# A change to a kernel

A Trainium2 kernel in raw Bass. Each change is traced through the code before it is run; then its result is given, and at the end why.

## The inputs

From the reference program:

~~~python
D_MODEL = 1024
BATCH = 1
SEQ = 256
DEPTH = 2
CTX_LEN = 256
GRID_W = 64
HEAD_DIM = 64
ROPE_THETA = 10000.0
Q_BLOCK = 128
A_HEADS = 8
A_KV_HEADS = 2
W_HEADS = 8
W_KV_HEADS = 2
WINDOW = 128
SSM_HEADS = 16
SSM_HEAD_DIM = 64
SSM_INNER = SSM_HEADS * SSM_HEAD_DIM
SSM_GROUPS = 2
SSM_STATE = 128
SSM_CONV = 3
SSM_CONV_CH = SSM_INNER + 2 * SSM_GROUPS * SSM_STATE
SSM_CHUNK = 128
N_BRANCH = 3
IN_SPLITS = (A_HEADS * HEAD_DIM, A_KV_HEADS * HEAD_DIM, A_KV_HEADS * HEAD_DIM,
             W_HEADS * HEAD_DIM, W_KV_HEADS * HEAD_DIM, W_KV_HEADS * HEAD_DIM,
             SSM_INNER, SSM_CONV_CH, 2 * SSM_HEADS, N_BRANCH * D_MODEL)
IN_PROJ_WIDTH = sum(IN_SPLITS)
N_EXPERTS = 64
TOP_K = 8
N_EXPERT_GROUPS = 8
TOPK_GROUPS = 4
D_EXPERT = 256
D_SHARED = 256
ROUTED_SCALE = 2.5
MOE_BLOCK = 128
EPS = 1e-6
kernel_name = 'hybrid_gqa_ssd_swa_moe_dit'
~~~

The reference program's inputs, by name, type and shape:

~~~text
x: float32 [1, 256, 1024]
c: float32 [1, 1024]
ctx: float32 [1, 256, 1024]
c_ctx: float32 [1024]
w_ada: float32 [2, 1024, 6144]
b_ada: float32 [2, 6144]
g_mix_pre: float32 [2, 1024]
g_mix_post: float32 [2, 1024]
g_ffn_pre: float32 [2, 1024]
g_ffn_post: float32 [2, 1024]
w_in: float32 [2, 1024, 7200]
g_q_a: float32 [2, 64]
g_k_a: float32 [2, 64]
sink_w: float32 [2, 8]
ssm_conv_w: float32 [2, 3, 1536]
ssm_conv_b: float32 [2, 1536]
ssm_dt_bias: float32 [2, 2, 16]
ssm_a_log: float32 [2, 2, 16]
ssm_d: float32 [2, 16]
ssm_norm: float32 [2, 1024]
w_br_a: float32 [2, 512, 1024]
w_br_w: float32 [2, 512, 1024]
w_br_s: float32 [2, 1024, 1024]
w_out: float32 [2, 1024, 1024]
w_router: float32 [2, 1024, 64]
b_router: float32 [2, 64]
we_gate: float32 [2, 64, 1024, 256]
we_up: float32 [2, 64, 1024, 256]
we_down: float32 [2, 64, 256, 1024]
ws_gate: float32 [2, 1024, 256]
ws_up: float32 [2, 1024, 256]
ws_down: float32 [2, 256, 1024]
~~~

## The kernel

This version passes the check below. Parts that the changes do not touch are left out, as marked.

~~~python
import numpy as np
from contextlib import ExitStack
import concourse.bass as bass
from concourse import mybir
F32 = mybir.dt.float32
ALU = mybir.AluOpType
ACT = mybir.ActivationFunctionType
AX = mybir.AxisListType
P = 128
D = 1024
KD = D // P
DEPTH = 2
LAT_TILES, CTX_TILES = 2, 2
TILES = LAT_TILES + CTX_TILES
TOK = TILES * P
SEG = LAT_TILES * P
HD = 64
HEADS, KV = 8, 2
# ... lines 19 to 22 left out
N_EXP, D_EXP = 64, 256
EPS = 1e-6
NEG = -1.0e30
SCALE = HD ** -0.5
ROUTED_SCALE = 2.5
TOP_K = 8
# ... lines 29 to 32 left out
HALF = P // 2
STATIC = 4
SINGLES = ((0, 34), (4, 8))
# ... lines 36 to 43 left out
XSTEPS = 11
X0 = 3
# ... lines 46 to 56 stand in the diff
C_ID, C_UT, C_LT, C_NA, C_NB, C_COS, C_SIN, C_TRI8, C_IOTA, C_TOKV, C_KROW, C_KCOL, C_THR, C_EID, C_COL, C_ONE, C_MOD, C_QUARTER, C_END = (
# ... lines 58 to 83 stand in the diff
    a, b = SINGLES[l]
    if l == 0:
# ... lines 86 to 88 left out
    return sum(slot in slots and b == 0 for _, slots, b in moe_steps(l)) + (slot == 2)
def constants():
# ... lines 91 to 117 left out
    half = HD // 2
# ... lines 119 to 128 left out
def ring_jobs():
    jobs, ends = [], [0]
# ... lines 131 to 147 left out
def build(nc, a, cst_d, out):
    jobs, ring_ends = ring_jobs()
    job_at = {j: i for i, j in enumerate(jobs)}
    out_tiles = [TILES, LAT_TILES]
    before = BEFORE
    ctx = ExitStack()
    with ctx:
        top = [nc.sbuf_base + 31 & ~31]
        def at(name, shape, offset, dt=F32):
            return nc.alloc_sbuf_tensor_at(name, shape, dt, offset=offset)
        def region(nbytes):
            o = top[0]
            top[0] += nbytes + 31 & ~31
            return o
        sems = {}
        def instance(name):
# ... lines 164 to 171 left out
            if stem[:-1].endswith("norm"):
                both = before[stem[:-1]]
                return stem[:-1], (both if l == "_1" else 0) + (both // 2 if stem[-1] == "1" else 0)
            return stem, before[stem] if l == "_1" else 0
        def sem(name):
            name = instance(name)[0]
            if name not in sems:
                sems[name] = ctx.enter_context(nc.semaphore(name))
            return sems[name]
        def stage(name, value):
            return sem(name), value + instance(name)[1]
        x = at("x", [P, TILES, D], region(TILES * D * 4))
        r_ring = region(RING * KD * NCH * 4)
        ring = at("ring", [P, RING, KD, NCH], r_ring)
        r_qT = region(10 * TOK * 4)
        bcc = at("bcc", [P, 4, TOK], region(4 * TOK * 4))
# ... lines 188 to 195 stand in the diff
        mT = at("mT", [P, KD, TOK], r_bc)
        cst = at("cst", [P, C_END], region(C_END * 4))
        r_qk = region(TILES * 1536 * 4)
# ... lines 199 to 208 left out
        xp = [at(f"xp{i}", [P, 2, SEG + 2], r_qT + i * XPB) for i in range(2)]
        cacc = at("cacc", [P, 2, TOK], r_qT + 2 * XPB)
        cu = at("cu", [P, 2, TOK], r_qT + 2 * XPB + 2 * TOK * 4)
        r_mod = r_qT + KD * TOK * 4
# ... lines 213 to 218 stand in the diff
        r_xs = region(TILES * SI * 4)
        xs = at("xs", [P, TILES, SI], r_xs)
        ysT = at("ysT", [P, KD, TOK], r_bc)
# ... lines 222 to 240 left out
        hgT = at("hgT", [P, 2, 2, P], r_t + 2 * D_EXP * 4)
# ... lines 242 to 269 left out
        dsk = at("dsk", [P, SH], region(64))
        brt = at("brt", [P, N_EXP], region(256))
        crow = at("crow", [4 * CONV_T + KD, P], region(512))
        ccol = at("ccol", [P, 4 * CONV_T + KD], region((4 * CONV_T + KD) * 4))
# ... lines 274 to 283 stand in the diff
        tsbq = at("tsbq", [N_EXP, QUARTERS, QUARTERS, P // QUARTERS], r_mvf)
# ... lines 285 to 289 left out
        place = at("place", [P, 2], region(32))
        stat = at("stat", [P, 8, 64], region(8 * 64 * 4))
        cT = at("cT", [P, 16], region(64))
        r_crw = region(512)
# ... lines 294 to 299 stand in the diff
        he_d = nc.dram_tensor("h_extra", (TOK, ROW - D), F32, kind="Internal").ap()
        modp_d = nc.dram_tensor("modulation_products", (2 * DEPTH, QUADS, 3, 2, D), F32, kind="Internal").ap()
        mod_d = nc.dram_tensor("modulation", (2 * DEPTH, 6 * D), F32, kind="Internal").ap()
        y_d = nc.dram_tensor("routed_rows", (TOK * TOP_K, D), F32, kind="Internal").ap()
        ident = cst[:, C_ID:C_ID + P]
# ... lines 305 to 311 left out
        wgu = [sem(f"gate_up_loaded{i}_0") for i in range(EXP_SLOTS)]
        wdn = [sem(f"down_loaded{i}_0") for i in range(EXP_SLOTS)]
# ... lines 314 to 316 left out
            return comb[b], stage(f"comb{b}_{l}", 16 * (u // ROW_SLOTS[l] + 1))
# ... lines 318 to 330 stand in the diff
            return mcol[:, s * KD + k:s * KD + k + 1]
        def normed_rows(t):
            return (hn if t < 2 else hn_late)[:, t % 2, :]
        def list_column(l, i):
            ranks, _, b = moe_steps(l)[i]
            alone, pairs, late = list_places(l)
# ... lines 337 to 345 left out
        def quarter_column(i):
            ranks, _, b = moe_steps(0)[i]
# ... lines 348 to 401 left out
        def ring_source(j):
            l, kind, n = jobs[j]
            rows = lambda w, c: w[:, c:c + NCH].rearrange("(k p) n -> p k n", p=P)
            if kind in ("ada0", "ada1"):
                return rows(a["w_ada"][l], (3 * D if kind == "ada1" else 0) + n * NCH)
            if kind in ("xbc", "qkv", "z", "gate"):
                base = {"xbc": COL_XBC, "qkv": COL_QKV, "z": COL_Z, "gate": COL_GATE}[kind]
                return rows(a["w_in"][l], base + n * NCH)
            if kind == "br" and n < 4:
                w = a[("w_br_a", "w_br_w")[n // 2]][l][:, (n % 2) * NCH:(n % 2 + 1) * NCH]
                return [(slice(g * HD, (g + 1) * HD), w[g * GQ * HD:(g + 1) * GQ * HD, :].rearrange("(h d) n -> d h n", d=HD)) for g in range(KV)]
# ... lines 413 to 418 stand in the diff
            j = job_at[(l, kind, n)]
# ... lines 420 to 427 left out
            def mark(self, ins, s=None):
                s = s if s is not None else self.own
                self.n[s.name] = self.n.get(s.name, 0) + 1
                ins.then_inc(s, 1)
            def run(self, ins, s=None):
                s = s if s is not None else self.own
                self.mark(ins, s)
                self.eng.wait_ge(s, self.n[s.name])
        block = ctx.enter_context(nc.Block())
        @block.sync
        def _(sp):
            def load_ring(j):
                if j >= RING:
                    sp.wait_ge(*last_use(j - RING))
                src = ring_source(j)
# ... lines 443 to 449 stand in the diff
            def load_down(slot, wd):
                load_weight(slot, 2, wd, D, wdn[slot])
            def expert(l, e):
                return [a[n][l, bass.ds(e, 1)].rearrange("o r n -> (o r) n") for n in ("we_gate", "we_up", "we_down")]
            sp.dma_start(cst[:, :], cst_d[:, 0:C_END]).then_inc(cond, 16)
            sp.dma_start(crw[0:8, :], a["c"].rearrange("o (k p) -> (o k) p", p=P)).then_inc(cond, 16)
            sp.dma_start(crw[8:16, :], a["c_ctx"].rearrange("(k p) -> k p", p=P)).then_inc(cond, 16)
            sp.dma_start(x[:, 0:LAT_TILES, :], a["x"][0].rearrange("(t p) d -> p t d", p=P)).then_inc(sem("x_loaded"), 16)
# ... lines 458 to 465 stand in the diff
                sp.wait_ge(sem("mod_written"), 16 * sets_before(l + 1))
                load_gate_up(2, a["ws_gate"][l], a["ws_up"][l])
                load_down(2, a["ws_down"][l])
                for j in range(ring_ends[l + 1] - RING, ring_ends[l + 1]):
                    sp.wait_ge(*last_use(j))
                steps = moe_steps(l)
                user = {}
                for i, (ranks, slots, block_) in enumerate(steps):
# ... lines 474 to 476 left out
                    if i == (STATIC, STATIC // 2)[l]:
                        sp.wait_ge(*stage(f"order_ready_{l}", 1))
                    ids = [r if r < STATIC else sp.value_load(xl[0:1, ORDER + r:ORDER + r + 1], min_val=0, max_val=N_EXP - 1) for r in ranks]
                    ws = [expert(l, e) for e in ids]
# ... lines 481 to 487 stand in the diff
                        if s in user:
# ... lines 489 to 496 stand in the diff
                n = sp.value_load(xl[0:1, X_COUNT:X_COUNT + 1], min_val=0, max_val=MAX_EXTRA[l])
                if l + 1 < DEPTH:
                    sp.wait_ge(*stage(f"mm_down_{l}", max(user[0], user[1]) + 1))
                    for j in range(ring_ends[l + 1], ring_ends[l + 1] + RING):
                        load_ring(j)
                sp.wait_ge(*stage(f"mm_down_{l}", len(steps)))
                with sp.Fori(0, extra_groups(l)) as o:
                    with sp.If(o * XG < n):
                        with sp.Fori(0, XG) as k:
                            j = o * XG + k
                            with sp.If(j < n):
                                e = sp.value_load(xl[0:1, bass.ds(j + X_EXPERT, 1)], min_val=0, max_val=N_EXP - 1)
                                sp.wait_ge(sem(f"x_step_{l}"), j * XSTEPS + (X0 - XSTEPS + 9))
                                for i, w in enumerate(expert(l, e)):
                                    load_weight(2, i, w, D if i == 2 else D_EXP, sem(f"x_weights_{l}"))
                                sp.wait_ge(sem(f"x_step_{l}"), j * XSTEPS + (X0 + 9))
                                sp.sem_inc(sem("sync_passed"), 1)
            sp.wait_ge(phase, 2 * len(PHASES))
            sp.dma_start(out[0].rearrange("(t p) d -> p t d", p=P), x[:, 0:LAT_TILES, :]).then_inc(sem("out_written"), 16)
            sp.wait_ge(sem("out_written"), 16)
        @block.gpsimd
        def _(pool):
            def rows(dst, src):
                pool.dma_start(dst, src).then_inc(param, 16)
            def dispatch(l):
                nt = out_tiles[l]
                def write_rows(t):
                    pool.wait_ge(*stage(f"hn_norm1_{l}", t + 1))
                    pool.dma_start((h_d if l else hq_d)[t * P:(t + 1) * P, 0:D], normed_rows(t)).then_inc(sem(f"h_written{t % 2}_{l}"), 16)
# ... lines 526 to 531 stand in the diff
                for i in range(XG_SLOTS):
                    nc.gpsimd.memset(xg[i][:, :], 0.0).then_inc(sem(f"rows_zeroed_{l}"), 1)
# ... lines 534 to 538 left out
                steps = moe_steps(l)
# ... lines 540 to 565 left out
                    gather(i)
                for i in range(len(steps)):
# ... lines 568 to 575 stand in the diff
                pool.wait_ge(*stage(f"list_ready_{l}", 1))
# ... lines 577 to 606 left out
            def mod_params(m):
                l, half = m // 2, m % 2
                if m:
                    pool.wait_ge(sem("mod_written"), 16 * m)
                pool.wait_ge(sem("mod_cleared"), m + 1)
                for s in range(2):
                    for v_ in range(3):
                        r = v_ * 16 + s * 8
                        pool.dma_start(mbias[r:r + 8, :], a["b_ada"][l, (half * 3 + v_) * D:(half * 3 + v_ + 1) * D].rearrange("(r p) -> r p", p=P))\
                            .then_inc(sem("mod_params"), 16)
                    for i, n in enumerate((("g_mix_pre", "g_mix_post"), ("g_ffn_pre", "g_ffn_post"))[half]):
                        r = 16 * (i + 1) + s * 8
                        pool.dma_start(mgain[r:r + 8, :], a[n][l].rearrange("(r p) -> r p", p=P)).then_inc(sem("mod_params"), 16)
            def mod_sums(m, chunks, rows):
                for n in chunks:
# ... lines 622 to 634 stand in the diff
                lo, hi = (0, 4 * D) if part == 0 else (4 * D, 6 * D)
                dst = bc1 if part == 0 else bc[:, 2:3]
                pool.dma_start(dst.rearrange("p v s n -> p (v s n)"), mod_d[m, lo:hi].partition_broadcast(P))\
                    .then_inc(sem(("mod_loaded", "gate_loaded")[part]), 16)
            def layer_params(l):
# ... lines 640 to 645 left out
                rows(brt[:, :], a["b_router"][l].partition_broadcast(P))
                rows(wdt[:, :, :], a["w_in"][l][:, COL_DT:COL_DT + 32].rearrange("(k p) n -> p k n", p=P))
            def norm_weight(l):
                rows(crow[48:56, :], a["ssm_norm"][l].rearrange("(k p) -> k p", p=P))
# ... lines 650 to 656 stand in the diff
                    mod_load(2 * l, 1)
                pool.wait_ge(phase, phase_start(l, "inproj"))
                for h in range(HEADS + KV):
# ... lines 660 to 666 stand in the diff
                pool.wait_ge(phase, phase_start(l, "attn"))
# ... lines 668 to 680 left out
        def _(pe):
            def mms(o, pairs, start=True, stop=True):
                for i, (lt, rh) in enumerate(pairs):
                    last = nc.tensor.matmul(o, lt, rh, start=start and i == 0, stop=stop and i == len(pairs) - 1)
                return last
# ... lines 686 to 690 left out
            nc.tensor.transpose(ps[:, 0, 0:16], crw[:, :], cst[0:16, C_ID:C_ID + 16]).then_inc(sem("mm_cond"), 1)
            pe.wait_ge(sem("cond_silu"), 2)
            pe.wait_ge(sem("banks_cleared"), 1)
            for l in range(DEPTH):
                nt = out_tiles[l]
                def mod_chunk(m, n):
                    w, ready = chunk(m // 2, f"ada{m % 2}", n)
                    pe.wait_ge(*ready)
                    bank = 7 - n % 2 if m == 0 else 7
                    done = 6 * m + n - (1 if m == 0 else 0)
                    if done > 0:
                        pe.wait_ge(sem("ev_mod"), done)
                    for k in range(KD):
                        j = k % QUADS
                        last = nc.tensor.matmul(ps[j * QCOLS:j * QCOLS + 2, bank, :], cT[:, k::8], w[:, k, :], start=k < QUADS, stop=k >= KD - QUADS)
                    last.then_inc(sem("mm_ada"), 1)
                def param_columns(l):
# ... lines 708 to 716 stand in the diff
                    for b in range(2):
                        u = 2 * t + b
                        if u >= 2:
                            pe.wait_ge(*stage(f"ev_{kind}_{l}", u - 1))
# ... lines 721 to 731 stand in the diff
                    if ct >= 2:
# ... lines 733 to 771 left out
                        pe.wait_ge(sem("ev_mod"), 6)
# ... lines 773 to 797 left out
                def scores(u):
# ... lines 799 to 803 left out
                    for g in range(KV):
                        part = slice(g * HD, (g + 1) * HD)
# ... lines 806 to 882 left out
                def outputs(u):
                    t, g = u // SG, u % SG
                    pe.wait_ge(*stage(f"masked_{l}", u + 1))
                    for p in range(4):
                        for i in range(2):
                            for h in (2 * p, 2 * p + 1):
                                c = (g * 8 + h) * HD
                                rows_, w = ((xs[:, t, c:c + HD], pup), (xdb[:, u % 2, h * HD:(h + 1) * HD], pex))[i]
# ... lines 891 to 918 left out
                for bn in range(6):
                    b, n = bn // 2, bn % 2
# ... lines 921 to 927 stand in the diff
                    pe.wait_ge(*g_ready)
# ... lines 929 to 931 left out
                    for t in range(nt):
                        if u >= 2:
                            pe.wait_ge(*stage(f"gated_{l}", u - 1))
                        mms(ps[:, u % 2, :], [(hT[:, k, t * P:(t + 1) * P], wg[:, k, :]) for k in range(KD)]).then_inc(sem(f"mm_gate_{l}"), 1)
# ... lines 936 to 1030 left out
                steps = moe_steps(l)
# ... lines 1032 to 1037 left out
                def gate_up(par, slots, bank=2, ks=range(KD)):
                    w = P // len(slots)
                    for k in ks:
# ... lines 1041 to 1047 stand in the diff
                    for n in range(2):
# ... lines 1049 to 1055 stand in the diff
                    for k in blocks:
                        m = nc.tensor.transpose(ps[:, k // 4, k % 4 * P:(k % 4 + 1) * P], xg[i % XG_SLOTS][:, k:D:KD], ident)
# ... lines 1058 to 1066 left out
                def do_gu(i):
# ... lines 1068 to 1073 left out
                    gate_up(i % 2, steps[i][1]).then_inc(sem(f"mm_gu_{l}"), 1)
# ... lines 1075 to 1154 left out
                for t in range(nt):
                    if t:
                        pe.wait_ge(*stage(f"combined_{l}", 3 * t))
                    for j in range(2):
                        rows_, landed = row_piece(l, t, 2 * j)
# ... lines 1160 to 1171 left out
        def _(act):
# ... lines 1173 to 1177 left out
            nc_a.activation(cT[:, :], cT[:, :], ACT.Copy).then_inc(sem("cond_silu"), 1)
            act.sem_inc(sem("cond_silu"), 1)
            for l in range(DEPTH):
                nt = out_tiles[l]
                def end():
                    act.wait_ge(do.own, do.n.get(do.own.name, 0))
# ... lines 1184 to 1192 stand in the diff
                def norm_squares(half, t, l=l):
                    if half:
                        act.wait_ge(*stage(f"xup_out_{l}", t + 1))
                    elif l:
                        act.wait_ge(*stage(f"xup_post_{l - 1}", t + 1))
                    do.run(nc_a.activation((junk_out if half else junk_in)[:, :], x[:, t, :], ACT.Square, accum_out=stat[:, 0, 16 + t:17 + t]), sem(f"sq_norm{half}_{l}"))
                def norm_root(half, t, l=l):
                    act.wait_ge(*stage(f"inv_norm{half}_{l}", t + 1))
                    do.run(nc_a.activation(stat[:, 2, 16 + t:17 + t], stat[:, 1, 16 + t:17 + t], ACT.Sqrt), sem(f"rstd_norm{half}_{l}"))
                def norm_turned(half, t, l=l):
                    for b in range(2):
                        u = 2 * t + b
                        act.wait_ge(*stage(f"mm_norm{half}_{l}", u + 1))
                        if half == 0 and l:
                            s = 0 if t < LAT_TILES else 1
                            for i in range(4):
                                k = 4 * b + i
                                ins = nc_a.activation(hT[:, k, t * P:(t + 1) * P], ps[:, u % 2, i * P:(i + 1) * P], ACT.Identity,
                                                      scale=scale_column(s, k), bias=shift_column(s, k))
                                do.mark(ins, sem(f"ev_norm0_{l}") if i == 3 else None)
                            continue
                        do.run(nc_a.activation(hT[:, 4 * b:4 * b + 4, t * P:(t + 1) * P],
                                               ps[:, (2 if half else 0) + u % 2, :].rearrange("p (k n) -> p k n", n=P), ACT.Copy), sem(f"ev_norm{half}_{l}"))
# ... lines 1216 to 1218 left out
                def post_tile(name, t, src, junk_):
                    if name == "post":
                        act.wait_ge(*stage(f"combined_{l}", 3 * (t + 1)))
                    do.run(nc_a.activation(junk_[:, :], src[:, t, :], ACT.Square, accum_out=stat[:, 0, t:t + 1]), sem(f"sq_{name}_{l}"))
                    act.wait_ge(*stage(f"inv_{name}_{l}", t + 1))
                    do.run(nc_a.activation(stat[:, 2, t:t + 1], stat[:, 1, t:t + 1], ACT.Sqrt), sem(f"rstd_{name}_{l}"))
                if l == 0:
# ... lines 1226 to 1241 stand in the diff
                for ct in range(CONV_T + 1):
                    if l == 0 and ct in (8, CONV_T):
                        mod_evac(0, 4 if ct == 8 else 5)
# ... lines 1245 to 1258 left out
                def evac_qT(t):
                    nonlocal e
                    for ty in range(2):
                        for part in range(2):
                            if part == 0 and not has_q(l, t):
                                continue
                            if l == 0 and e == 0:
                                act.wait_ge(sem("mod_written"), 16)
# ... lines 1267 to 1295 left out
                for i in range(len(units) + 1):
                    if i < len(units):
# ... lines 1298 to 1303 left out
                        for g in range(KV):
                            do.mark(nc_a.activation(pr[:, 2 * (i % 2) + g, 0:n], ps[:, 2 * (i % 2) + g, 0:n], ACT.Exp, bias=stat[:, 3, col + g:col + g + 1],
                                                    scale=SCALE, accum_out=stat[:, 4, col + g:col + g + 1]), sem(f"prob_{l}"))
# ... lines 1307 to 1340 left out
                for u in range(nt * SG):
# ... lines 1342 to 1344 left out
                    two = ps[:, 1 + 2 * (u % 2):3 + 2 * (u % 2), :].rearrange("p a (h n) -> p (a h) n", n=P)
# ... lines 1346 to 1418 left out
                steps = moe_steps(l)
# ... lines 1420 to 1457 left out
                act.wait_ge(*stage(f"ev_ya_{l}", len(steps)))
# ... lines 1459 to 1475 left out
        def _(dve):
            do = Steps(dve, sem("dve_order"))
# ... lines 1478 to 1480 left out
            for l in range(DEPTH):
# ... lines 1482 to 1489 stand in the diff
                    do.run(v.tensor_tensor(mparts[r, 0, :], mparts[r, 0, :], mgain[r, :], ALU.mult), sem("mod_done"))
                def clear_gains():
                    do.run(v.memset(mgain[:, :], 1.0), sem("mod_cleared"))
# ... lines 1493 to 1501 left out
                def norm_inverse(half, t, l=l):
                    dve.wait_ge(*stage(f"sq_norm{half}_{l}", t + 1))
                    inverse_of(16 + t, D, sem(f"inv_norm{half}_{l}"))
                def norm_rows(half, t, l=l):
                    s, row = 0 if t < LAT_TILES else 1, normed_rows(t)
                    dve.wait_ge(*stage(f"rstd_norm{half}_{l}", t + 1))
                    if half == 0:
                        do.run(v.tensor_scalar(row, x[:, t, :], stat[:, 2, 16 + t:17 + t], None, ALU.mult), sem(f"hn_norm0_{l}"))
                        return
                    dve.wait_ge(sem("mod_loaded"), 16 * (l + 1))
# ... lines 1512 to 1520 stand in the diff
                    inverse_of(t, D, sem(f"inv_{name}_{l}"))
                    dve.wait_ge(*stage(f"rstd_{name}_{l}", t + 1))
                    dve.wait_ge(sem("gate_loaded"), 16 * (2 * l + 1 + (name == "post")))
                    do.run(v.scalar_tensor_tensor(tmp[:, :], src[:, t, :], stat[:, 2, t:t + 1], bc[:, 2, s, :], ALU.mult, ALU.mult))
                    do.run(v.tensor_tensor(x[:, t, :], x[:, t, :], tmp[:, :], ALU.add), sem(f"xup_{name}_{l}"))
                if l == 0:
                    clear_gains()
                    dve.wait_ge(cond, 48)
# ... lines 1529 to 1542 stand in the diff
                dve.wait_ge(phase, phase_start(l, "inproj"))
                for i in range(2):
# ... lines 1545 to 1549 left out
                for ct in range(CONV_T):
# ... lines 1551 to 1558 left out
                    do.run(v.scalar_tensor_tensor(o, src[:, :, 2:SEG + 2], wcol(2), o, ALU.mult, ALU.add), sem(f"conv_{l}"))
# ... lines 1560 to 1585 left out
                def rope(t, ty):
# ... lines 1587 to 1612 left out
                        do.mark(v.tensor_tensor(qd, qs, q4(rt[:, 0:512]), ALU.add) if t < LAT_TILES else v.tensor_copy(qd, qs))
# ... lines 1614 to 1620 stand in the diff
                    w = (10 - h0) * HD
                    src = qk[:, t, h0 * HD:640]
# ... lines 1623 to 1628 left out
                    do.run(v.reciprocal(stat[:, 1, tile], stat[:, 0, tile]), sem(f"inv_qk_{l}"))
# ... lines 1630 to 1641 left out
                for i in range(len(units) + 2):
                    if i < len(units):
# ... lines 1644 to 1646 left out
                        two = lambda r: stat[:, r, col:col + KV]
# ... lines 1648 to 1718 left out
                            dve.wait_ge(sem("mod_written"), 16 * (2 * l + 2))
# ... lines 1720 to 1849 left out
                def list_round(r, s=None):
                    top, rows = tsb[:, HALF + r * TOP_K:HALF + (r + 1) * TOP_K], vrank[:, 0:nt * P]
# ... lines 1852 to 1868 left out
                alone, pairs, late = list_places(l)
# ... lines 1870 to 1873 left out
                for first, stop, col in pairs:
                    cols = slice(col, col + (stop - first) // 2)
# ... lines 1876 to 1889 left out
                steps = moe_steps(l)
# ... lines 1891 to 1901 left out
                def stage_rows(i):
# ... lines 1903 to 1905 left out
                    for j, r in enumerate(ranks):
                        rows = slice(j * h, (j + 1) * h)
# ... lines 1908 to 1921 left out
                for i in range(len(steps)):
# ... lines 1923 to 1946 left out
                    if i == LIST_STEP[l] + 1:
                        dve.wait_ge(*stage(f"mm_all_lists_{l}", 1))
                        cols = slice(0, nt * N_EXP)
# ... lines 1950 to 1983 left out
                def add_rows(t, j):
                    rows_, landed = row_piece(l, t, 2 * j + 1)
# ... lines 1986 to 2119 left out
          'w_router', 'b_router', 'we_gate', 'we_up', 'we_down', 'ws_gate', 'ws_up', 'ws_down']
# ... lines 2121 to 2127 stand in the diff
        arrays[f"in_{name}"] = v
# ... lines 2129 to 2135 left out
~~~

## The check

Each version is built for the chip and then run in the instruction-level simulator with its race detector on. The run must end, and the outputs must be finite and agree with the reference within bounds. A version can fail by a data race, a semaphore race, a deadlock, NaN or inf, wrong values, a read of memory that it has not written, or a refusal by the build. The simulator fills memory that was never written with NaN and refuses most reads of bytes that still belong to an earlier tile.

## Change 1, to the kernel above

~~~diff
--- before.py
+++ after.py
@@ -46,11 +46,10 @@
 NCH = 512
 COL_XBC, COL_DT, COL_QKV, COL_Z, COL_GATE = 2560, 4096, 0, 1536, 4128
 RING = 3
-EXP_SLOTS = 5
-SLOT_ORDER = (0, 1, 3, 2, 4)
-DMA_SCRATCH = 4096
+EXP_SLOTS = 4
 QUADS, QCOLS = 4, 32
 QUARTERS = 4
+FIRST_ON_ACT = ((6, 1), (7, 0), (7, 1))
 GATHERED = (16 * (QUARTERS + 1), 16)
 X_GATHERED = (32, 16)
 LOOP_SEMS = ("x_step", "x_gath", "x_scat", "x_weights", "x_staged")
@@ -58,26 +57,23 @@
     0, 128, 256, 384, 512, 640, 768, 896, 960, 1025, 1029, 1093, 1094, 1102, 1103, 1107, 1108, 1109, 1110)
 def moe_steps(l):
     one = lambda r, s: ((r,), (s,), 0)
+    two = lambda r, s: ((r, r + 1), (s, s + 1), 0)
     if l == 0:
         steps = [one(r, s) for r, s in enumerate((0, 1, 3, 2))]
         singles = [r for r in range(STATIC, SINGLES[0][1]) if r != TWICE[0]]
         singles.insert(22, TWICE[0])
-        n = STATIC
         for i in range(15):
-            for r in singles[2 * i:2 * i + 2]:
-                s = SLOT_ORDER[n % EXP_SLOTS]
+            for s in range(2):
+                r = singles[2 * i + s]
                 steps += [one(r, s)] + ([((r,), (s,), 1)] if r == TWICE[0] else [])
-                n += 1
-            r = SINGLES[0][1] + 2 * i
-            steps.append(((r, r + 1), tuple(SLOT_ORDER[(n + j) % EXP_SLOTS] for j in range(2)), 0))
-            n += 2
+            steps.append(two(34 + 2 * i, 2))
         return steps
     order = [(8 + 2 * i, 9 + 2 * i) for i in range(28)]
     for r in range(*SINGLES[1]):
         order.insert(18 + 3 * (r - SINGLES[1][0]), (r,))
-    steps, at_slot = [((0, 1), (0, 1), 0), ((2, 3), (3, 2), 0)], STATIC
+    steps, at_slot = [((0, 1), (0, 1), 0), ((2, 3), (3, 2), 0)], 0
     for ranks in order:
-        steps.append((ranks, tuple(SLOT_ORDER[(at_slot + j) % EXP_SLOTS] for j in range(len(ranks))), 0))
+        steps.append((ranks, tuple((at_slot + j) % EXP_SLOTS for j in range(len(ranks))), 0))
         at_slot += len(ranks)
     return steps
 def list_places(l):
@@ -188,8 +184,8 @@
         r_btok = region(TILES * 2 * SN * 4)
         btok = at("btok", [P, TILES, 2 * SN], r_btok)
         hT = at("hT", [P, KD, TOK], region(KD * TOK * 4))
-        esl = at("esl", [P, EXP_SLOTS - 1, 3, 2048], r_ring)
-        assert top[0] - r_ring >= (EXP_SLOTS - 1) * 3 * 2048 * 4
+        esl = at("esl", [P, EXP_SLOTS, 3, 2048], r_ring)
+        assert top[0] - r_ring >= EXP_SLOTS * 3 * 2048 * 4
         r_bc = region(6 * D * 4)
         bc = at("bc", [P, 3, 2, D], r_bc)
         zs = at("zs", [P, TILES, D], r_bc)
@@ -213,6 +209,7 @@
         mstg = at("mstg", [P, NCH], r_mod)
         mparts = at("mparts", [48, QUADS, P], r_mod + 2048)
         mrow = mparts[:, 0, :]
+        mstg_odd = at("mstg_odd", [P, NCH], r_mod + 2048)
         r_bias = region(2 * P * 4)
         mbias = at("mbias", [48, P], r_bias)
         mgain = at("mgain", [48, P], r_bias + P * 4)
@@ -274,10 +271,7 @@
         r_wdt = region(KD * 32 * 4)
         wdt = at("wdt", [P, KD, 32], r_wdt)
         strict = at("strict", [P, 2, P], r_wdt)
-        r_five = region(3 * 4096)
         r_small = region(9 * P * 4)
-        assert r_small == r_five + 3 * 4096
-        fifth = [at("fifth_gate_up", [P, 2, 2048], r_five), at("fifth_down", [P, 2048], r_bc + 4 * D * 4)]
         dts = at("dts", [P, 9, 2, TILES, SH], r_small)
         yts = at("yts", [P, 4, P], r_small + 2 * P * 4)
         wr = at("wr", [P, KD, N_EXP], r_mvf)
@@ -294,6 +288,8 @@
         crw = at("crw", [16, P], r_crw)
         mcol = at("mcol", [P, 48], r_crw)
         cbm = at("cbm", [P, 2, P], region(2 * P * 4))
+        of_cond = place[:, 0:2]
+        bias_col, gain_col = stat[:, 3, 0:32], stat[:, 4, 0:32]
         ps = ctx.enter_context(nc.psum_tensor("ps", [P, 8, NCH], F32))
         h_d = nc.dram_tensor("h_rows", (LAT_TILES * P, ROW), F32, kind="Internal").ap()
         hq_d = nc.dram_tensor("h_quarters", (TOK, D), F32, kind="Internal").ap()
@@ -318,13 +314,6 @@
         def piece_summed(l, u):
             t, i = u // 4, u % 4
             return stage(f"combined_{l}", 3 * t + i // 2 + 1) if i % 2 else stage(f"mm_sum_{l}", 2 * t + i // 2 + 1)
-        def slot_part(s, i):
-            if s < EXP_SLOTS - 1:
-                return esl[:, s, i, :]
-            return fifth[1][:, :] if i == 2 else fifth[0][:, i, :]
-        def slot_gate_up(s):
-            both = esl[:, s, 0:2, :] if s < EXP_SLOTS - 1 else fifth[0][:, :, :]
-            return both.rearrange("p a (k n) -> p k a n", n=D_EXP)
         def scale_column(s, k):
             return mcol[:, 16 + s * KD + k:17 + s * KD + k]
         def shift_column(s, k):
@@ -413,6 +402,8 @@
             if kind == "br":
                 return rows(a["w_br_s"][l], (n % 2) * NCH)
             return rows(a["w_out"][l], n * NCH)
+        def stored_before(m, n):
+            return 6 * m + n - 4
         def parts(j):
             return KV if jobs[j][1] == "br" and jobs[j][2] < 4 else 1
         def chunk(l, kind, n):
@@ -443,7 +434,7 @@
                 for part, w in src if parts(j) > 1 else [(slice(0, P), src)]:
                     sp.dma_start(ring[part, j % RING, 0:w.shape[1], :], w).then_inc(full[j % RING], 16)
             def load_weight(slot, i, w, n, s):
-                sp.dma_start(slot_part(slot, i).rearrange("p (k n) -> p k n", n=n), w.rearrange("(p k) n -> p k n", p=P)).then_inc(s, 16)
+                sp.dma_start(esl[:, slot, i, :].rearrange("p (k n) -> p k n", n=n), w.rearrange("(p k) n -> p k n", p=P)).then_inc(s, 16)
             def load_gate_up(slot, wg, wu):
                 load_weight(slot, 0, wg, D_EXP, wgu[slot])
                 load_weight(slot, 1, wu, D_EXP, wgu[slot])
@@ -458,8 +449,6 @@
             sp.dma_start(x[:, LAT_TILES:, :], a["ctx"][0].rearrange("(t p) d -> p t d", p=P)).then_inc(sem("x_loaded"), 16)
             for l in range(DEPTH):
                 for j in range(ring_ends[l] + (RING if l else 0), ring_ends[l + 1]):
-                    if jobs[j] == (0, "xbc", 1):
-                        sp.wait_ge(sem("mod_done"), 1)
                     load_ring(j)
                 nt = out_tiles[l]
                 sp.wait_ge(*stage(f"mm_br_{l}", 6 * nt))
@@ -481,7 +470,7 @@
                     for w, s in zip(ws, slots):
                         if s in user:
                             sp.wait_ge(*stage(f"mm_gu_{l}", user[s] + 1))
-                        elif 2 <= s < EXP_SLOTS - 1:
+                        elif s >= 2:
                             sp.wait_ge(*stage(f"mm_sgu_{l}", nt))
                         load_gate_up(s, w[0], w[1])
                     for w, s in zip(ws, slots):
@@ -489,8 +478,6 @@
                             sp.wait_ge(*stage(f"mm_down_{l}", user[s] + 1))
                         elif s == 2:
                             sp.wait_ge(*stage(f"mm_sdown_{l}", nt))
-                        elif s == EXP_SLOTS - 1:
-                            sp.wait_ge(*stage(f"xup_out_{l}", nt))
                         load_down(s, w[2])
                         user[s] = i
                 sp.wait_ge(*stage(f"list_ready_{l}", 1))
@@ -526,6 +513,8 @@
                 for t in range(nt - 1):
                     write_rows(t)
                 write_rows(nt - 1)
+                pool.wait_ge(*stage(f"xup_out_{l}", nt))
+                mod_load(2 * l + 1, 1)
                 for i in range(2):
                     pool.wait_ge(*stage(f"h_written{i}_{l}", 16 * nt // 2))
                 pool.wait_ge(*stage(f"mm_wT_{l}", 1))
@@ -568,8 +557,6 @@
                     if i + XG_SLOTS < len(steps):
                         gather(i + XG_SLOTS)
                     scatter(i)
-                pool.wait_ge(*stage(f"mm_down_{l}", len(steps)))
-                mod_load(2 * l + 1, 1)
                 if l + 1 < DEPTH:
                     layer_params(l + 1)
                     norm_weight(l + 1)
@@ -622,13 +609,13 @@
                     pool.wait_ge(sem("ev_mod"), 6 * m + n + 1)
                     for s in range(2):
                         pool.dma_start(modp_d[m, :, n // 2, s, n % 2 * NCH:(n % 2 + 1) * NCH], mstg[s::QCOLS, :]).then_inc(sem("products_stored"), 16)
-                pool.wait_ge(sem("products_stored"), 192 * m + 32 * (chunks[-1] + 1))
+                pool.wait_ge(sem("products_stored"), 32 * stored_before(m, chunks[-1] + 1))
                 pool.dma_start(mparts[rows, :, :], modp_d[m].rearrange("j v s (k p) -> (v s k) j p", p=P)[rows]).then_inc(sem("mod_params"), 16)
             def mod_store(m):
-                if m:
-                    mod_sums(m, range(6), slice(0, 48))
-                pool.wait_ge(sem("mod_done"), m + 2)
-                pool.dma_start(mod_d[m].rearrange("(r p) -> r p", p=P), mrow).then_inc(sem("mod_written"), 16)
+                rows_ = slice(0 if m else 32, 48)
+                mod_sums(m, range(0 if m else 4, 6), rows_)
+                pool.wait_ge(sem("mod_done"), m + 1)
+                pool.dma_start(mod_d[m].rearrange("(r p) -> r p", p=P)[rows_], mrow[rows_]).then_inc(sem("mod_written"), 16)
             def mod_load(m, part):
                 if part == 0:
                     pool.wait_ge(sem("mod_written"), 16 * sets_with(m))
@@ -650,7 +637,6 @@
             layer_params(0)
             norm_weight(0)
             mod_params(0)
-            mod_sums(0, range(4), slice(0, 32))
             for l in range(DEPTH):
                 if l:
                     pool.wait_ge(*stage(f"xup_post_{l - 1}", out_tiles[l - 1]))
@@ -660,7 +646,6 @@
                     pool.dma_start(gqk[:, h * HD:(h + 1) * HD],
                                    a["g_q_a" if h < HEADS else "g_k_a"][l].partition_broadcast(P)).then_inc(sem("gqk_loaded"), 16)
                 if l == 0:
-                    mod_sums(0, range(4, 6), slice(32, 48))
                     mod_store(0)
                     pool.wait_ge(sem("mod_written"), 16)
                     mod_load(0, 1)
@@ -708,9 +693,20 @@
                     pe.wait_ge(param, params_at(l, 0))
                     nc.tensor.transpose(ps[:, 4, 0:56], crow[:, :], cst[0:56, C_ID:C_ID + 56]).then_inc(sem(f"mm_ccol_{l}"), 1)
                 def modulation_columns(m):
-                    r = 48 if m else 32
-                    pe.wait_ge(sem("mod_done"), m + 2 if m else 1)
-                    nc.tensor.transpose(ps[:, 7 if m else 5, 64:64 + r], mparts[0:r, 0, :], cst[0:r, C_ID:C_ID + r]).then_inc(sem("mm_mcol"), 1)
+                    pe.wait_ge(sem("mod_done"), m + 1)
+                    nc.tensor.transpose(ps[:, 7, 64:112], mparts[0:48, 0, :], cst[0:48, C_ID:C_ID + 48]).then_inc(sem("mm_mcol"), 1)
+                def first_params():
+                    pe.wait_ge(sem("mod_params"), 16 * 10)
+                    nc.tensor.transpose(ps[:, 5, 64:96], mbias[0:32, :], cst[0:32, C_ID:C_ID + 32])
+                    nc.tensor.transpose(ps[:, 5, 96:128], mgain[0:32, :], cst[0:32, C_ID:C_ID + 32]).then_inc(sem("mm_mcol"), 1)
+                def first_columns(n):
+                    pe.wait_ge(sem("ev_mod"), n + 1)
+                    if n == 0:
+                        pe.wait_ge(sem("of_cond_ready"), 1)
+                    for k in range(4):
+                        c = n // 2 * 16 + n % 2 * 4 + k
+                        m = mms(ps[:, 5, c:c + 9:8], [((mstg_odd if n % 2 else mstg)[:, k * P:(k + 1) * P], of_cond)])
+                    m.then_inc(sem("mm_mcol"), 1)
                 def norm_tile(half, t, l=l):
                     kind = f"norm{half}"
                     pe.wait_ge(*stage(f"hn_{kind}_{l}", t + 1))
@@ -721,11 +717,20 @@
                         cols = [slice(4 * b + i, D, KD) if half else slice((4 * b + i) * P, (4 * b + i + 1) * P) for i in range(4)]
                         transposes(2 + u % 2 if half else u % 2, [normed_rows(t)[:, c] for c in cols]).then_inc(sem(f"mm_{kind}_{l}"), 1)
                 if l == 0:
-                    for n in range(4):
-                        mod_chunk(0, n)
-                        norm_tile(0, n)
+                    mod_chunk(0, 0)
+                    norm_tile(0, 0)
+                    norm_tile(0, 1)
+                    first_params()
+                    mod_chunk(0, 1)
+                    first_columns(0)
+                    norm_tile(0, 2)
+                    norm_tile(0, 3)
+                    mod_chunk(0, 2)
+                    first_columns(1)
+                    mod_chunk(0, 3)
+                    first_columns(2)
                     param_columns(0)
-                    modulation_columns(0)
+                    first_columns(3)
                 pe.wait_ge(phase, phase_start(l, "inproj"))
                 def conv_transposes(ct):
                     pe.wait_ge(*stage(f"conv_u_{l}", ct + 1))
@@ -921,7 +926,7 @@
                     if bn == 4:
                         if l + 1 < DEPTH:
                             modulation_columns(2 * l + 2)
-                            pe.wait_ge(sem("mcol_ready"), l + 2)
+                            pe.wait_ge(sem("mcol_ready"), l + 3)
                         row_transposes("gn", nt, y)
                     wg, g_ready = chunk(l, "gate", bn)
                     wb, b_ready = chunk(l, "br", bn)
@@ -1041,7 +1046,7 @@
                         for j, s in enumerate(slots):
                             rows = slice(j * w, (j + 1) * w)
                             m = nc.tensor.matmul(ps[rows, bank, :].rearrange("p (a n) -> p a n", a=2), xgT[:, par, k, rows],
-                                                 slot_gate_up(s)[:, k], start=k == 0, stop=k == KD - 1)
+                                                 esl[:, s, 0:2, :].rearrange("p a (k n) -> p k a n", n=D_EXP)[:, k], start=k == 0, stop=k == KD - 1)
                     return m
                 def down(par, slots):
                     w = P // len(slots)
@@ -1049,7 +1054,7 @@
                         for c in range(2):
                             for j, s in enumerate(slots):
                                 rows = slice(j * w, (j + 1) * w)
-                                m = nc.tensor.matmul(ps[rows, 4 + n, :], hgT[:, par, c, rows], slot_part(s, 2)[:, c * D + n * NCH:c * D + (n + 1) * NCH],
+                                m = nc.tensor.matmul(ps[rows, 4 + n, :], hgT[:, par, c, rows], esl[:, s, 2, c * D + n * NCH:c * D + (n + 1) * NCH],
                                                      start=c == 0, stop=c == 1)
                     return m
                 def x_blocks(i, blocks):
@@ -1184,9 +1189,12 @@
                     act.sem_inc(phase, 1)
                 def mod_evac(m, n):
                     act.wait_ge(sem("mm_ada"), 6 * m + n + 1)
-                    if 6 * m + n:
-                        act.wait_ge(sem("products_stored"), 32 * (6 * m + n))
-                    do.run(nc_a.activation(mstg[:, :], ps[:, 7 - n % 2 if m == 0 else 7, :], ACT.Copy), sem("ev_mod"))
+                    if stored_before(m, n) > 0:
+                        act.wait_ge(sem("products_stored"), 32 * stored_before(m, n))
+                    elif n >= 2:
+                        act.wait_ge(sem("mm_mcol"), n if n < 4 else 5)
+                    stage_ = mstg_odd if m == 0 and n in (1, 3) else mstg
+                    do.run(nc_a.activation(stage_[:, :], ps[:, 7 - n % 2 if m == 0 else 7, :], ACT.Copy), sem("ev_mod"))
                 def rstd(src, n, waits, ready):
                     act.wait_ge(*waits)
                     do.run(nc_a.activation(stat[:, 2, 0:n], stat[:, 1, 0:n], ACT.Sqrt), ready)
@@ -1226,16 +1234,20 @@
                     for t in range(TILES):
                         norm_squares(0, t)
                         norm_root(0, t)
-                    for n in range(4):
-                        mod_evac(0, n)
-                        norm_turned(0, n)
+                    mod_evac(0, 0)
+                    norm_turned(0, 0)
+                    norm_turned(0, 1)
+                    mod_evac(0, 1)
+                    norm_turned(0, 2)
+                    norm_turned(0, 3)
+                    mod_evac(0, 2)
+                    mod_evac(0, 3)
                     act.sem_inc(phase, 1)
                     param_columns(0)
-                    act.wait_ge(sem("mcol_ready"), 1)
-                    for k in range(4, KD):
-                        for s in range(2):
-                            part = hT[:, k, s * SEG:(s + 1) * SEG]
-                            do.mark(nc_a.activation(part, part, ACT.Identity, scale=scale_column(s, k), bias=shift_column(s, k)))
+                    act.wait_ge(sem("mcol_ready"), 2)
+                    for k, s in FIRST_ON_ACT:
+                        part = hT[:, k, s * SEG:(s + 1) * SEG]
+                        do.mark(nc_a.activation(part, part, ACT.Identity, scale=scale_column(s, k), bias=shift_column(s, k)))
                     end()
                 act.wait_ge(phase, phase_start(l, "inproj"))
                 act.wait_ge(*stage(f"xp_zero_{l}", 2))
@@ -1482,8 +1494,9 @@
                 nt = out_tiles[l]
                 def end():
                     dve.sem_inc(phase, 1)
-                def modulation(m, r=slice(0, 48)):
-                    dve.wait_ge(sem("mod_params"), 16 * (11 * (m + 1) + (m > 0 or r.start > 0)))
+                def modulation(m):
+                    r = slice(0 if m else 32, 48)
+                    dve.wait_ge(sem("mod_params"), 16 * 11 * (m + 1))
                     do.run(v.tensor_tensor(mparts[r, 0:2, :], mparts[r, 0:2, :], mparts[r, 2:4, :], ALU.add))
                     do.run(v.tensor_tensor(mparts[r, 0, :], mparts[r, 0, :], mparts[r, 1, :], ALU.add))
                     do.run(v.scalar_tensor_tensor(mparts[r, 0, :], mparts[r, 0, :], cst[r, C_MOD:C_MOD + 1], mbias[r, :], ALU.add, ALU.add))
@@ -1512,9 +1525,17 @@
                     do.run(v.scalar_tensor_tensor(row, x[:, t, :], stat[:, 2, 16 + t:17 + t], bc1[:, 1, s, :], ALU.mult, ALU.mult))
                     do.run(v.tensor_tensor(row, row, bc1[:, 0, s, :], ALU.add), sem(f"hn_norm1_{l}"))
                 def modulation_columns(m):
-                    dve.wait_ge(sem("mm_mcol"), m // 2 + 1)
-                    r = 48 if m else 32
-                    do.run(v.tensor_copy(mcol[:, 0:r], ps[:, 7 if m else 5, 64:64 + r]), sem("mcol_ready"))
+                    dve.wait_ge(sem("mm_mcol"), m // 2 + 5)
+                    do.run(v.tensor_copy(mcol[:, :], ps[:, 7, 64:112]), sem("mcol_ready"))
+                def first_columns(half):
+                    cols = lambda z: z.rearrange("p (v s k) -> p v s k", v=2, k=KD)[:, :, :, 4 * half:4 * half + 4]
+                    dve.wait_ge(sem("mm_mcol"), 4 + half)
+                    do.run(v.tensor_tensor(cols(mcol[:, 0:32]), cols(ps[:, 5, 0:32]), cols(bias_col), ALU.add))
+                    do.run(v.tensor_tensor(cols(mcol[:, 0:32]), cols(mcol[:, 0:32]), cols(gain_col), ALU.mult), sem("mcol_ready"))
+                def modulate_first(pairs):
+                    for k, s in pairs:
+                        part = hT[:, k, s * SEG:(s + 1) * SEG]
+                        do.mark(v.tensor_scalar(part, part, scale_column(s, k), shift_column(s, k), ALU.mult, ALU.add))
                 def post_rows(name, t, src):
                     s = 0 if t < LAT_TILES else 1
                     dve.wait_ge(*stage(f"sq_{name}_{l}", t + 1))
@@ -1529,14 +1550,16 @@
                     for t in range(TILES):
                         norm_inverse(0, t)
                         norm_rows(0, t)
-                    modulation(0, slice(0, 32))
+                    do.run(v.tensor_reduce(of_cond, ident.rearrange("p (j c) -> p c j", c=QCOLS)[:, 0:2], AX.X, ALU.add), sem("of_cond_ready"))
+                    dve.wait_ge(sem("mm_mcol"), 1)
+                    do.run(v.tensor_copy(stat[:, 3:5, 0:32], ps[:, 5, 64:128].rearrange("p (a n) -> p a n", a=2)))
+                    do.run(v.tensor_scalar(bias_col[:, 16:32], bias_col[:, 16:32], 1.0, None, ALU.add))
                     end()
-                    modulation_columns(0)
                     dve.wait_ge(*stage("ev_norm0_0", 2 * TILES))
-                    for k in range(4):
-                        for s in range(2):
-                            part = hT[:, k, s * SEG:(s + 1) * SEG]
-                            do.mark(v.tensor_scalar(part, part, scale_column(s, k), shift_column(s, k), ALU.mult, ALU.add))
+                    first_columns(0)
+                    modulate_first([(k, s) for k in range(4) for s in range(2)])
+                    first_columns(1)
+                    modulate_first([(k, s) for k in range(4, KD) for s in range(2) if (k, s) not in FIRST_ON_ACT])
                     dve.wait_ge(do.own, do.n[do.own.name])
                     sinks(0)
                     end()
@@ -1614,7 +1637,7 @@
                     ks, kd = cur[:, nh * HD - P:nh * HD], rq[:, u % 2, 512:640]
                     do.run(v.tensor_tensor(kd, ks, rt[:, 512:640], ALU.add) if t < LAT_TILES else v.tensor_copy(kd, ks), sem(f"roped_{l}"))
                 if l == 0:
-                    modulation(0, slice(32, 48))
+                    modulation(0)
                 for t in range(TILES):
                     dve.wait_ge(*stage(f"ev_proj_{l}", qkv_until(l, t)))
                     h0 = 0 if has_q(l, t) else HEADS
@@ -2121,7 +2144,7 @@
 def kernel(**inputs):
     import concourse.bacc as bacc
     from concourse.bass_utils import run_bass_kernel_spmd
-    nc = bacc.Bacc("TRN2", target_bir_lowering=False, num_devices=1, dynamic_dma_scratch_size=DMA_SCRATCH)
+    nc = bacc.Bacc("TRN2", target_bir_lowering=False, num_devices=1)
     arrays, aps = {}, {}
     for name in _NAMES:
         v = np.ascontiguousarray(inputs[name])
~~~

### Trace

1. The hunks in order.
- Constants: `EXP_SLOTS` 5→4, `SLOT_ORDER` and `DMA_SCRATCH` go, `FIRST_ON_ACT` arrives.
- `moe_steps`: slots modulo 4.
- Memory: `esl` holds all slots, `fifth` and `r_five` go, `mstg_odd` sits on the bytes of `mparts`, `of_cond` on `place`, `bias_col`/`gain_col` on `stat`.
- `slot_part` and `slot_gate_up` go; `stored_before` arrives.
- SP: the `mod_done` wait and the fifth-slot `xup_out` wait go.
- Pool: `mod_load(2l+1, 1)` moves earlier in `dispatch`; `mod_sums`/`mod_store` are renumbered.
- PE: `first_params` and `first_columns` write bank 5; waits are renumbered.
- ACT: `mod_evac` waits and staging, and a shorter modulation loop.
- DVE: `modulation`, `modulation_columns`, `first_columns`, `modulate_first`, the reduction to `of_cond`.
- The default DMA scratch returns.

2. Space. Removing `r_five` frees 3·4096 = 12288 bytes per partition. The default scratch is 16 KiB against 4096, which costs 12288. The two cancel. `esl` needs 4·24576 = 98304 bytes, the figure the old assertion also required. No growth remains.

3. Expert slots. In layer 0 the static steps use 0, 1, 3, 2, then singles use 0 and 1 and pairs use (2,3). In layer 1, `at_slot` starts at 0, so the order begins (0,1), (2,3), and after a single it can be (3,0). Each reload waits `mm_gu` or `mm_down` at `user[s] + 1`. First loads into 2 and 3 wait `mm_sgu` at `nt`. Ring bytes are 49152, which is slots 0 and 1; the ring reload waits `max(user[0], user[1]) + 1`. Slot reuse is covered.

4. Does the moved gate load overwrite live bytes? `bc[:, 2]` starts at `r_bc + 16384`; `zs`, `mT` and `ysT` each take exactly 16384 bytes and stop there. The last readers of the mix gate are `post_rows("out", ...)`, and `pool.wait_ge(*stage(f"xup_out_{l}", nt))` follows them. The fifth down weight no longer lives there. The gate for `post` is still awaited at 16·(2l+2). The removed `mm_down` wait also preceded `layer_params(l + 1)`; the body of `scatter` is left out, so its replacement cannot be read.

5. Modulation counts. `mod_params(0)` issues 6 + 4 = 10 DMAs, so `first_params` at 160 fits, and the sum load makes 176 = 16·11. For m=1 the count is 352, as `modulation` asks. `stored_before(0, 6)` is 2, giving 64: chunks 4 and 5, 32 each. For m=1 it is 8, giving 256, and 64 + 6·32 = 256. `mod_evac(0, 5)` waits 32 and `mod_evac(1, 0)` waits 64; both stores already have their chunks.

6. `mm_mcol`: `first_params` gives 1, the four column groups give 2 to 5, m=2 gives 6; DVE waits `m // 2 + 5` = 6. `mcol_ready`: two halves give 1 and 2, m=2 gives 3, and PE waits `l + 3` = 3. `mod_done` is now m+1 on every printed side. Only rows 32:48 of `mod_d[0]` are written, and `mod_load(0, 1)` reads 4D:6D, exactly rows 32:48.

7. Can the startup order deadlock? PE runs chunk 0, tiles 0 and 1, params, chunk 1, then columns 0 with `ev_mod` 1. ACT evacuates chunk 0 first. `mod_evac(0, 2)` needs `mm_mcol` 2, already issued before chunk 2; `mod_evac(0, 3)` needs 3, issued before chunk 3. Columns 3 need `ev_mod` 4, reached after that. `mod_evac(0, 4)` needs 5. There is no cycle.

8. Staging aliases. `mstg_odd` shares bytes with `mparts`. The first `mparts` load follows `ev_mod` 5 and 6, and `mod_evac(0, 4)` waits `mm_mcol` 5, after the last PE read of `mstg_odd`. That pair is ordered.

9. Arithmetic. `of_cond[p, c]` is 1 where p mod 32 = c, for c = 0, 1. The matmul sums the four partial rows per condition. For n=3, k=3 the output columns are 16+4+3 = 23 and 31, which are v=1, k=7, s=0 and 1. The idle rows of `mstg` also enter with weight 0, so they must be finite; PE waits `banks_cleared`, whose producer is left out. Bias, +1 on columns 16:32 and gain match the old formula. The DVE operations take one PSUM input each. `FIRST_ON_ACT` and the DVE list are disjoint over `hT`.

10. Is bank 5 ordered between PE and DVE? After `mm_mcol` reaches 1, DVE runs `v.tensor_copy(stat[:, 3:5, 0:32], ps[:, 5, 64:128]...)`. PE goes on to `mod_chunk(0, 1)`, where `done` = 0 and so no `ev_mod` wait, then `first_columns(0)`, which waits `ev_mod` 1 (ACT) and `of_cond_ready` 1. DVE raises the latter before the copy. Its PE write to `ps[:, 5, c:c+9:8]` therefore has no edge from the DVE read of bank 5. Columns 0:32 and 64:128 differ, but the bank and all four quadrants are the same.

11. The same question for the results. DVE `first_columns(0)` waits `mm_mcol` 4 and reads bank 5, k = 0..3. PE `first_columns(3)` waits only `ev_mod` 4 from ACT, then writes v=1, k = 4..7 of bank 5. `mod_evac(0, 3)` waits `mm_mcol` 3, never DVE. The PE writes and the DVE read can run together. The Trainium skill's page on PSUM (Partial Sum Buffer) says that a TensorE write and a VectorE read in one bank and quadrant collide even at disjoint columns, and that guards must go by bank. The old code transposed once into bank 5 and then copied, with no following PE write before the phase wait.

12. Weighing. Counts, slots, aliases and space close on printed lines. The bank 5 overlap of steps 10 and 11 stays open: bytes are disjoint, so a byte-exact detector would let it go, while a bank-wise one stops at it first. The forecast is a PSUM bank conflict at startup of layer 0, with real doubt resting on the detector's granularity.

Verdict before the run: it fails with a data race (chance of passing: 47 in 100).

### Result

The version failed with a data race.

~~~text
PsumBankConflict: PSUM bank conflict (core 0): DVE READ(ps) and the earlier PE WRITE(ps) both use PSUM bank 5, partitions 0-31, and nothing orders them: the earlier instruction is PE instruction #38 and engine DVE is only synchronized with PE instructions through #27.
Prior Instruction I-4807 :  PE Matmult out=[dt.float32@ps_set+2562:[[4096, 128], [8, 2]]] in=[dt.float32@place_151_set:[[2, 128], [1, 2]], dt.float32@mstg_72_set+256:[[512, 128], [1, 128]]] start_tensor_calc=True stop_tensor_calc=True tile_size=(128, 128) tile_position=(0, 0) 
Current Instruction I-14073 : DVE TensorCopy wait:S[mm_mcol]>=1 out=[dt.float32@stat_152_set+192:[[512, 128], [64, 2], [1, 32]]] in=[dt.float32@ps_set+2624:[[4096, 128], [1, 64]]]  update:S[dve_order]++1
~~~

## Trying a fix

Step 10 found it: the write at 2562 is `first_columns(0)` with k=2, bank 5; the DVE copy at 2624 waits only `mm_mcol` 1. Raising `of_cond_ready` on the copy orders the pair. Step 11's overlap needs a wait for 5 in both halves.

~~~diff
--- before.py
+++ after.py
@@ -1530,5 +1530,5 @@
                 def first_columns(half):
                     cols = lambda z: z.rearrange("p (v s k) -> p v s k", v=2, k=KD)[:, :, :, 4 * half:4 * half + 4]
-                    dve.wait_ge(sem("mm_mcol"), 4 + half)
+                    dve.wait_ge(sem("mm_mcol"), 5)
                     do.run(v.tensor_tensor(cols(mcol[:, 0:32]), cols(ps[:, 5, 0:32]), cols(bias_col), ALU.add))
                     do.run(v.tensor_tensor(cols(mcol[:, 0:32]), cols(mcol[:, 0:32]), cols(gain_col), ALU.mult), sem("mcol_ready"))
@@ -1551,7 +1551,7 @@
                         norm_inverse(0, t)
                         norm_rows(0, t)
-                    do.run(v.tensor_reduce(of_cond, ident.rearrange("p (j c) -> p c j", c=QCOLS)[:, 0:2], AX.X, ALU.add), sem("of_cond_ready"))
+                    do.run(v.tensor_reduce(of_cond, ident.rearrange("p (j c) -> p c j", c=QCOLS)[:, 0:2], AX.X, ALU.add))
                     dve.wait_ge(sem("mm_mcol"), 1)
-                    do.run(v.tensor_copy(stat[:, 3:5, 0:32], ps[:, 5, 64:128].rearrange("p (a n) -> p a n", a=2)))
+                    do.run(v.tensor_copy(stat[:, 3:5, 0:32], ps[:, 5, 64:128].rearrange("p (a n) -> p a n", a=2)), sem("of_cond_ready"))
                     do.run(v.tensor_scalar(bias_col[:, 16:32], bias_col[:, 16:32], 1.0, None, ALU.add))
                     end()
~~~

PE now writes columns only after the bank 5 copy has completed, and DVE waits for the reduction before it copies. Both result reads follow the fourth column group. No cycle arises: `first_params` precedes the PE wait, and `first_columns(3)` needs nothing later from DVE. All counts stay. The remaining risk is a fault elsewhere that the startup stop hid, such as the moved gate load or `layer_params` without its old wait, which rest on left-out lines. Chance of passing: 80 in 100.

The patched version passed the check.

The run confirms that the patched startup passes; the patched version was not run on a chip. The patch cures both overlaps in bank 5. It gives up PE's start on `first_columns(0)` during the copy and DVE's half 0 during the fourth column group. "needs a wait for 5" is too strong: columns for k = 4..7 in another free bank would also do. Neither hunk was tested alone.

## Why change 1 failed

The deciding rule is bank and quadrant, by the Trainium skill's PSUM page: a TensorE write and a VectorE read there need an order between them even at disjoint columns.

Before the change, PE transposed into bank 5 once, `mm_mcol` held the DVE copy until that was done, and no PE write to the bank followed before the phase wait.

A chip is exposed too (not run): by that page, such an overlap raises `PSUM_COLLISION`, and the read can return wrong data.

The trace in hindsight. The forecast was right, though at 47 in 100 it leaned only slightly that way. Step 10 decided it and named the very pair.

The result settles step 12's doubt about the detector: it goes by bank.

Step 11's second conflict was not reached in the failing run. The patched version orders it as well, so no run showed it by itself.

Step 4's `scatter` and step 9's producer of `banks_cleared` rested on left-out lines; the passing run brought up no fault at either.

To carry over. When a change makes PE write more small results into a PSUM bank that another engine already reads, check for each such read what holds back the next PE write to that bank and quadrant; disjoint columns and a semaphore raised before the read do not.
